# A change to a kernel

A Trainium2 kernel in raw Bass. Each change is traced through the code before it is run; then its result is given, and at the end why.

## The inputs

From the reference program:

~~~python
D_MODEL = 1024
BATCH = 1
SEQ = 256
DEPTH = 2
DEC_BATCH = 8
DEC_SEQ = 8
PAST_LEN = 2048
PAGE_SIZE = 128
SSD_HEAD_DIM = 64
SSD_WIDTH = D_MODEL
SSD_HEADS = SSD_WIDTH // SSD_HEAD_DIM
SSD_GROUPS = 2
SSD_STATE = 128
CONV_WIDTH = 4
CONV_DIM = SSD_WIDTH + 2 * SSD_GROUPS * SSD_STATE
SSD_CHUNK = 128
RET_HEADS = 4
RET_WIDTH = D_MODEL
RET_V_DIM = RET_WIDTH // RET_HEADS
RET_QK_DIM = RET_V_DIM // 2
RET_CHUNK = 128
ROPE_BASE = 10000.0
MIX_WIDTH = SSD_WIDTH + RET_WIDTH
IN_SIZES = (SSD_WIDTH, CONV_DIM, SSD_HEADS, RET_HEADS * RET_QK_DIM, RET_HEADS * RET_QK_DIM, RET_WIDTH, RET_WIDTH)
IN_DIM = SSD_WIDTH + CONV_DIM + SSD_HEADS + 2 * RET_HEADS * RET_QK_DIM + 2 * RET_WIDTH
N_MEM = 256
XA_HEADS = 4
XA_HEAD_DIM = D_MODEL // XA_HEADS
N_EGROUPS = 4
EXPERTS_PER_GROUP = 4
N_EXPERTS = N_EGROUPS * EXPERTS_PER_GROUP
TOP_K = 2
EXPERT_FF = D_MODEL // 2
RMS_EPS = 1e-6
kernel_name = 'hymba_ssd_retention_hmoe_decode_step'
~~~

The reference program's inputs, by name, type and shape:

~~~text
x_prompt: float32 [1, 256, 1024]
x_sample: float32 [8, 8, 1024]
mem_prompt: float32 [1, 256, 1024]
state_ssm: float32 [2, 8, 16, 64, 128]
state_conv: float32 [2, 8, 3, 1536]
state_ret: float32 [2, 8, 4, 128, 256]
cache_mem_k: float32 [2, 8, 256, 4, 256]
cache_mem_v: float32 [2, 8, 256, 4, 256]
norm_mix: float32 [2, 1024]
w_in: float32 [2, 1024, 5648]
conv_w: float32 [2, 4, 1536]
conv_b: float32 [2, 1536]
dt_bias: float32 [2, 16]
a_log: float32 [2, 16]
d_skip: float32 [2, 16]
ssd_gain: float32 [2, 1024]
ret_gain: float32 [2, 1024]
w_out: float32 [2, 2048, 1024]
norm_mem: float32 [2, 1024]
w_mq: float32 [2, 1024, 1024]
w_mk: float32 [2, 1024, 1024]
w_mv: float32 [2, 1024, 1024]
w_mo: float32 [2, 1024, 1024]
norm_ffn: float32 [2, 1024]
w_rg: float32 [2, 1024, 4]
b_rg: float32 [2, 4]
w_re: float32 [2, 1024, 16]
b_re: float32 [2, 16]
w_gate: float32 [2, 16, 1024, 512]
w_up: float32 [2, 16, 1024, 512]
w_down: float32 [2, 16, 512, 1024]
norm_final: float32 [1024]
~~~

## The kernel

This version passes the check below. Parts that the changes do not touch are left out, as marked.

~~~python
from contextlib import ExitStack
import numpy as np
import concourse.bass as bass
from concourse import mybir
F32 = mybir.dt.float32
ACT = mybir.ActivationFunctionType
ALU = mybir.AluOpType
AX = mybir.AxisListType
P = 128
DEPTH = 2
D = 1024
KD = D // P
SEQ = 256
DB, DS = 8, 8
NS = DB * DS
T = SEQ + NS
PAST = 2048
H, HD, G, N = 16, 64, 2, 128
CW = 4
CC = 12
RH, DK, DV = 4, 128, 256
# ... lines 22 to 32 left out
BANK = 512
TOK0 = [0, 128, 256]
TOKN = [128, 128, 64]
# ... lines 36 to 47 left out
GB = DB // 4
LG = 4 * DS
TILE0 = [0, 128, 256, 256 + LG]
# ... lines 51 to 68 left out
def layout_of(sizes):
    at, n = {}, 0
    for name, size in sizes:
        at[name] = n
# ... lines 73 to 94 left out
    half = DK // 2
# ... lines 96 to 122 left out
def build(nc, stream, params, consts, x_in, mem_in, y_out, st_out, conv_out, mk_out, mv_out):
    with ExitStack() as ctx:
        def sb(name, *shape):
            return ctx.enter_context(nc.sbuf_tensor(name, [P, *shape], F32))
        def sem(name):
            return ctx.enter_context(nc.semaphore(name))
# ... lines 129 to 135 left out
        states_out = sb("states_out", 2, 2048)
# ... lines 137 to 154 left out
        psum = ctx.enter_context(nc.psum_tensor("psum", [P, 8, BANK], F32))
# ... lines 156 to 166 left out
        decays = view(work, 5120, 2, BANK)
        decays_of = [decays, view(k_mem[:].rearrange("p a b -> p (a b)"), 1024, 2, BANK)]
        xbc = view(work, 6724, CC, T)
        kq = view(work, 10564, 2 * RH, T)
        v_tok = view(work, 13124, 3, D)
        x_tok = view(work, 16196, 3, D)
        conv_acc = view(work, 16196, 2, XOUT)
        dt_tmp = view(work, 16196 + 2 * XOUT, 6, T)
        b_tok = view(work, 19268, 3, G * N)
        k_tok = view(work, 20036, 3, RH * DK)
# ... lines 177 to 180 left out
        x_last = hflat[:, 0:D]
        b_last = hflat[:, D:D + G * N]
        q_dec_s = hflat[:, 1280:1536].rearrange("p (h t) -> p h t", h=RH)
        off_tok = hflat[:, 1536:1536 + D]
        v_last = states_out[:, 1, 0:D]
        k_last = states_out[:, 1, D:D + RH * DK]
        new_of = [states_out[:, 0, :], states_out[:, 1, :], work[:, 13124:13124 + 2048]]
        x_of = [x_tok[:, t, :] for t in range(3)] + [x_last]
# ... lines 189 to 194 stand in the diff
        wide = view(work, 5376, 3, GB * P)
        vt_mem = view(work, 16196, KD, M)
        v_mem = view(work, 0, 2, D)
# ... lines 198 to 200 left out
        o_tok = view(work, 12800, GB, D)
# ... lines 202 to 204 left out
        h_tok = view(work, 3072, 3, D)
        h_packed = view(work, 6144, 2, KD, 2 * CAP)
        picked = view(work, 8192, 2, 3, 2 * CAP)
        slot_rows = [view(work, 3072, D), view(work, 4096, D)]
        picked_ts = [view(work, at, T) for at in (8960, 5120, 5440, 5760)]
        hidden = view(work, 9280, 4 * P)
        hidden_t = view(work, 9792, FC, P)
        y_pair = view(work, 10304, D)
# ... lines 213 to 247 left out
        ident, ones = k_("ident", P), k_("ones", P)
# ... lines 249 to 261 left out
        s_proj = sem("s_proj")
# ... lines 263 to 271 left out
        s_t = sem("s_t")
        s_tout = [sem(f"s_tout{i}") for i in range(2)]
# ... lines 274 to 288 left out
        s_o = sem("s_o")
        s_oout = sem("s_oout")
# ... lines 291 to 298 stand in the diff
        s_offadd = sem("s_offadd")
        s_otok = sem("s_otok")
# ... lines 301 to 375 left out
        d_again = sem("d_again")
        s_tstore = sem("s_tstore")
# ... lines 378 to 383 stand in the diff
            return slots[slot_of(q)]
        def sum_bank(L, k):
# ... lines 386 to 390 left out
        def tok(t):
            return slice(TOK0[t], TOK0[t] + TOKN[t])
        def rows_in(t, half):
            return slice(0, P) if t < 2 else slice(NS * half, NS * (half + 1))
        TILES = [(0, slice(0, P)), (1, slice(0, P)), (2, slice(0, NS)), (2, slice(NS, P))]
        def cols(t):
            return slice(TILE0[t], TILE0[t] + LN[t])
        def rows_of(t):
            if t < 2:
# ... lines 400 to 406 stand in the diff
            return psum[:, 7, 0:M] if c >= 6 and c % 2 == 0 else psum[:, 4, M:2 * M]
        def place_of(step):
            return (step // 4, step % 4) if step < 8 else (step - 6, 0)
        def heads_of(t):
            hb = BANK // LN[t]
# ... lines 412 to 458 left out
        def _(pe):
# ... lines 460 to 491 left out
            def transposes(outs_ins):
                for o, i in outs_ins:
# ... lines 494 to 506 stand in the diff
                    if n < 2 * KD:
                        pe.wait_ge(s_vout, L * 2 * KD + n + 1)
                    else:
                        pe.wait_ge(s_evac, L * 29 + n - 2 * KD + 1)
                def project(q0, chunks, banks=4, src=h, gained=None):
                    nonlocal n_proj
                    for c in chunks:
# ... lines 514 to 520 left out
                        products(psum[:, n_proj % banks, 0:T], w, (c % 4) * SLAB, P, src, gained).then_inc(s_proj, 1)
# ... lines 522 to 524 left out
                project(Q_V, [0], src=x_gained, gained=L * NNORM)
                sums_of_squares(L, 0)
                project(Q_V, range(1, 8), src=x_gained)
# ... lines 528 to 533 left out
                for j in range(KD):
                    q = 32 * (j % 4)
                    mm = pe.matmul(psum[q:q + H, n_proj % 4, 0:T], w[:, j * H:(j + 1) * H], h[:, j, :],
                                   start=(j < 4), stop=(j >= 4), skip_group_check=True)
                    if j == 0:
                        first(mm)
                mm.then_inc(s_proj, 1)
                n_proj += 1
                nt = 0
# ... lines 543 to 550 left out
                def turn(group, t):
                    nonlocal nt
                    if nt >= 4:
                        pe.wait_ge(s_tout[nt % 2], turned_by(L, nt - 4))
                    b = 4 + nt % 4
                    for i, src in enumerate(group):
# ... lines 557 to 567 stand in the diff
                for t in range(3):
                    for half in range(2):
                        turn([xbc[:, 4 * half + i, :] for i in range(4)], t)
                for t in range(3):
                    turn([xbc[:, 8 + i, :] for i in range(2)], t)
                pe.wait_ge(s_dtv, (L + 1) * 4)
                pe.wait_ge(s_wide, L + 1)
                pe.wait_ge(s_tout[nt % 2], turned_by(L, nt - 4))
                b = 4 + nt % 4
                for t in range(4):
                    for i, src in enumerate((dt_row, acum_row)):
                        pe.transpose(psum[:, b, (4 * i + t) * H:(4 * i + t + 1) * H],
                                     src[0:H, cols(t)] if t < 2 else wide[0:H, i, (t - 2) * P:(t - 1) * P],
                                     ident[0:H, 0:H])
                for gb in range(GB):
                    mm = pe.transpose(psum[:, b, (8 + gb) * H:(9 + gb) * H], wide[0:H, 2, gb * P:(gb + 1) * P],
                                      ident[0:H, 0:H])
                mm.then_inc(s_t, 1)
                nt += 1
                def scores_cb(t):
                    for u in ((t,) if t < 2 else (2, 3)):
                        for g in range(G):
                            at = g * P + (u - t) * LG
                            for r, c in rows_of(u):
# ... lines 592 to 598 stand in the diff
                def project_memory(chunks):
                    nonlocal n_mem
                    for _ in range(chunks):
# ... lines 602 to 613 left out
                def chunk_states(t):
                    pe.wait_ge(s_xdec, L * 4 + t + 1)
                    for g in range(G):
                        mm = pe.matmul(psum[:, 2 + g, 0:BANK], b_tok[:, t, g * N:(g + 1) * N],
                                       x_tok[:, t, g * BANK:(g + 1) * BANK], start=True, stop=True)
                    mm.then_inc(s_cs, 1)
                def retention_scores(t):
                    for u in ((t,) if t < 2 else (2, 3)):
                        n = LN[u]
                        for r in range(RH):
                            at = (u - t) * RH * n + r * n
                            for s, c in rows_of(u):
# ... lines 626 to 639 stand in the diff
                    n = LN[t]
# ... lines 641 to 661 stand in the diff
                    if step == 4:
                        pe.wait_ge(s_csout, L * 2 + 1)
# ... lines 664 to 667 left out
                    for hh in range(hb):
# ... lines 669 to 671 left out
                        mm = pe.matmul(o, x_of[t][:, hd * HD:(hd + 1) * HD], dec[:, 0, hh * n:(hh + 1) * n],
                                       start=True, stop=(t != 1), skip_group_check=True)
                        if t == 1:
                            mm = pe.matmul(o, states_out[:, 0, hd * HD:(hd + 1) * HD],
                                           dec[:, 1, hh * n:(hh + 1) * n],
                                           start=False, stop=True, skip_group_check=True)
                    mm.then_inc(s_y, 1)
                for t in range(3):
# ... lines 680 to 687 left out
                    if t < 2:
                        for r in range(RH):
                            for e in range(2):
                                o = psum[:, 2 + r // 2, (r % 2) * 2 * P + e * P:(r % 2) * 2 * P + (e + 1) * P]
                                mm = pe.matmul(o, v_tok[:, t, r * DV + e * P:r * DV + (e + 1) * P],
                                               decays[:, 0, r * P:(r + 1) * P], start=True, stop=(t == 0),
                                               skip_group_check=True)
                                if t == 1:
                                    mm = pe.matmul(o, states_out[:, 0, 1024 + r * DV + e * P:1024 + r * DV + (e + 1) * P],
                                                   decays[:, 1, r * P:(r + 1) * P], start=False, stop=True,
                                                   skip_group_check=True)
                        mm.then_inc(s_o, 1)
                        for r in range(RH):
                            mm = pe.matmul(psum[:, r // 2, (r % 2) * DV:(r % 2 + 1) * DV],
                                           k_tok[:, t, r * DK:(r + 1) * DK], v_tok[:, t, r * DV:(r + 1) * DV],
                                           start=True, stop=True)
# ... lines 704 to 709 stand in the diff
                                    c = 2 * r + e
                                    at = (gb * RH + r) * LG
                                    mm = pe.matmul(psum[:, 7, c * NS + gb * LG:c * NS + (gb + 1) * LG],
                                                   v_of[2 + gb][:, r * DV + e * P:r * DV + (e + 1) * P],
                                                   decays[:, 0, at:at + LG], start=True, stop=True)
                        mm.then_inc(s_o, 1)
                def from_states(k):
# ... lines 717 to 722 left out
                    for i in range(RH if ret else G):
                        width = DV if ret else BANK
                        src = q_dec_s[:, i, :] if ret else xbc[:, 10 + i, tok(2)]
                        for j in range(4):
                            own = gb * LG + j * DS
                            a = j * 1024 + i * width
                            mm = pe.matmul(psum[32 * j:32 * j + DS, 5 + i * width // BANK,
                                                i * width % BANK:i * width % BANK + width],
                                           src[:, own:own + DS], w[:, a:a + width], start=True, stop=True,
                                           skip_group_check=True)
# ... lines 733 to 735 left out
                def turn_off(k):
                    pe.wait_ge(s_offtok, L * 4 + k + 1)
                    for c in range(KD):
                        mm = pe.transpose(psum[:, 5 + c // 4, (c % 4) * P:(c % 4 + 1) * P],
                                          off_tok[:, c * P:(c + 1) * P], ident)
# ... lines 741 to 743 left out
                def new_states(k, half):
                    ret, gb = STATES[k]
                    t = 2 + gb
                    u = 2 * k + half
                    if u > 0:
# ... lines 749 to 754 stand in the diff
                            if ret:
                                r = 2 * half + i
                                mm = pe.matmul(psum[:, j, i * DV:(i + 1) * DV], k_of[t][own, r * DK:(r + 1) * DK],
                                               v_of[t][own, r * DV:(r + 1) * DV], start=True, stop=True)
                            else:
                                mm = pe.matmul(psum[:, j, 0:BANK], b_of[t][own, half * N:(half + 1) * N],
                                               x_of[t][own, half * BANK:(half + 1) * BANK], start=True, stop=True)
# ... lines 762 to 776 left out
                for g in range(G):
# ... lines 778 to 802 left out
                for j in range(KD):
# ... lines 804 to 806 left out
                    for i in range(2 * KD):
# ... lines 808 to 810 left out
                        src = xbc[:, i, :] if i < KD else kq[:, i - KD, :]
# ... lines 812 to 819 left out
            def attention(L):
# ... lines 821 to 831 left out
                def scores(hp):
# ... lines 833 to 844 left out
                    for gb in range(GB):
# ... lines 846 to 849 left out
                        for rr in range(2):
                            for c in range(2):
                                k = 2 * (2 * hp + rr) + c
                                for b in range(4):
                                    own = SEQ + (4 * gb + b) * DS
# ... lines 855 to 885 left out
                def sample_out(hp):
                    pe.wait_ge(s_ptout, L * 8 + 4 * hp + 4)
                    for gb in range(GB):
# ... lines 889 to 891 left out
                        for rr in range(2):
                            for c in range(2):
                                for b in range(4):
                                    own = SEQ + gb * P + 32 * b
# ... lines 896 to 930 left out
            def moe(L):
                def turn_h(i):
# ... lines 933 to 935 left out
                    for c in range(4):
                        out, src = psum[rows_in(t, half), i % 5, c * P:(c + 1) * P], x_routed[:, 4 * half + c, tok(t)]
# ... lines 938 to 968 left out
                pe.matmul(psum[:, 7, 128:128 + 2 * E], k_("causal", P), sel[:, 0:2, :], start=True, stop=False,
                          skip_group_check=True)
# ... lines 971 to 975 left out
                pe.matmul(psum[:, 7, 128 + 2 * E:128 + 3 * E], ones, sel[:, 1, :], start=False, stop=True,
                          skip_group_check=True).then_inc(s_cnt, 1)
# ... lines 978 to 1150 left out
        def _(act):
            def square(L, k, j):
                if k == 0:
                    dst = h[:, j, :]
                else:
                    dst = squares[:, j % 2, :]
                    if j >= 2:
                        act.wait_ge(s_acc, (L * 2 + k - 1) * (KD - 2) + max(1, j - 2))
                act.activation(dst, x[:, j, :], ACT.Square, scale=D ** -0.5).then_inc(s_sq, 1)
# ... lines 1160 to 1166 left out
            def mixer(L):
# ... lines 1168 to 1174 left out
                def memory(chunks):
                    nonlocal n_mem
                    for _ in range(chunks):
                        c = n_mem
                        act.wait_ge(s_mkv, L * 16 + c + 1)
                        dst = k_mem[:, c, :] if c < KD else vt_mem[:, c - KD, :]
                        act.activation(dst, memory_out(c), ACT.Copy).then_inc(s_mkvout, 1)
                        n_mem += 1
                nt = 0
                def evac(dst, func=ACT.Copy, rows_=P, banks=4):
                    nonlocal n_evac
# ... lines 1186 to 1196 stand in the diff
                    b = n_evac % 4
                    act.activation(raw[:, c, CW - 1:XS0], psum[:, b, 0:SEQ], ACT.Copy)
                    act.activation(raw[:, c, XS0:XW].rearrange("p (b j) -> p b j", b=DB)[:, :, CW - 1:],
# ... lines 1200 to 1205 stand in the diff
                act.wait_ge(s_dtv, L * 4 + 1)
                act.activation(dt_tmp[0:H, 2, :], dt_tmp[0:H, 1, :], ACT.Exp, scale=-1.0).then_inc(s_dta, 1)
                act.activation(keep[0:H, 0:1], par[0:H, L, PAT["a_log"]:PAT["a_log"] + 1], ACT.Exp)
# ... lines 1209 to 1222 stand in the diff
                        act.activation(xbc[:, cc, 0:SEQ], a[:, 0:SEQ], ACT.Silu)
                        act.activation(xbc[:, cc, SEQ:T - DS].rearrange("p (b j) -> p b j", b=DB - 1),
                                       a[:, XS0:XS0 + 77].rearrange("p (b j) -> p b j", b=DB - 1)[:, :, 0:DS],
                                       ACT.Silu)
                        act.activation(xbc[:, cc, T - DS:T], a[:, XS0 + 77:XOUT], ACT.Silu).then_inc(s_silu, 1)
                for t in range(3):
# ... lines 1229 to 1249 stand in the diff
                    hb, banks = heads_of(t)
                    act.wait_ge(s_diff, L * 10 + step + 1)
                    dec = decays_of[step % 2]
                    if t == 1:
                        act.activation(dec[:, 1, :], bc_of[step % 2], ACT.Exp)
                    act.activation(dec[:, 0, :], dec[:, 0, :], ACT.Exp)
# ... lines 1256 to 1269 stand in the diff
                    if i < banks - 1:
                        continue
# ... lines 1272 to 1280 left out
                for t in range(3):
                    memory(1)
                    act.wait_ge(s_o, L * 3 + t + 1)
                    if t < 2:
                        act.activation(kq[:, :, tok(t)].rearrange("p (a b) t -> p a b t", a=2),
                                       psum[:, 2:4, :].rearrange("p a (b t) -> p a b t", b=4), ACT.Copy)\
                            .then_inc(s_oout, 1)
                    else:
# ... lines 1289 to 1294 stand in the diff
                def off_to_tok(k):
                    act.wait_ge(s_off, L * 4 + k + 1)
                    act.activation(off_tok.rearrange("p (a n) -> p a n", a=2), psum[:, 5:7, :], ACT.Copy)\
# ... lines 1298 to 1306 left out
                act.activation(h[:, :, 0:SEQ], xbc[:, 0:KD, 0:SEQ], ACT.Square, scale=DV ** -0.5)
                memory(1)
                act.wait_ge(s_gated, L * 2 + 2)
                act.activation(h[:, :, tok(2)], xbc[:, 0:KD, tok(2)], ACT.Square, scale=DV ** -0.5).then_inc(s_sq6, 1)
# ... lines 1311 to 1325 left out
                for j in range(KD):
                    if 2 <= j < 6:
                        i = j - 2
                        act.wait_ge(s_vt, L * 4 + i + 1)
                        act.activation(v_mem[:, i // 2, (i % 2) * BANK:(i % 2 + 1) * BANK], psum[:, 4 + i % 2, :],
                                       ACT.Copy).then_inc(s_vtout, 1)
# ... lines 1332 to 1334 left out
            def attention(L):
# ... lines 1336 to 1344 left out
                def prompt_out(hp):
                    for j in range(4 * hp, 4 * hp + 4):
                        act.wait_ge(s_xo, L * KD + j + 1)
                        act.activation(h[:, j, 0:SEQ], psum[:, 4 + j % 4, 0:SEQ], ACT.Copy).then_inc(s_xoout, 1)
# ... lines 1349 to 1363 left out
            def moe(L):
# ... lines 1365 to 1387 left out
                for p in range(PAIRS):
# ... lines 1389 to 1398 left out
                    act.activation(y_pair[:, 0:BANK], psum[:, 2, :], ACT.Copy).then_inc(s_y0, 1)
                act.wait_ge(s_spilt, L + 1)
                with act.If(act.value_load(spilt[P - 1:P, L:L + 1], min_val=0, max_val=1) > 0):
                    act.wait_ge(d_gt, L + 1)
                    act.activation(gate_row[0:E, :], psum[0:E, 5, 0:T], ACT.Copy).then_inc(d_grow, 1)
                    for e in range(E):
                        act.wait_ge(d_gb, L * E + e + 1)
                        act.activation(all_gates[:, e, :], psum[:, 6, 0:T], ACT.Copy).then_inc(d_gbout, 1)
# ... lines 1407 to 1425 left out
        def _(dve):
# ... lines 1427 to 1433 left out
            def gained(L, gain, dst, j):
                a = PAT[gain] + j
                dve.tensor_scalar(dst[:, j, :], x[:, j, :], par[:, L, a:a + 1], None, ALU.mult).then_inc(s_gain, 1)
# ... lines 1437 to 1451 left out
            def mixer(L):
# ... lines 1453 to 1460 left out
                def values(c):
                    dve.wait_ge(s_proj, L * 45 + c + 1)
# ... lines 1463 to 1472 left out
                for j in range(2 * RH):
                    dve.wait_ge(s_proj, L * 45 + KD + j + 1)
                    tmp = rot_tmp[:, j % 2, :]
                    own = psum[:, (KD + j) % 4, 0:T]
                    dve.tensor_tensor(tmp[0:half], own[half:P], sin[half:P], ALU.mult)
                    dve.tensor_tensor(tmp[half:P], own[0:half], sin[0:half], ALU.mult)
                    dve.tensor_tensor(kq[:, j, :], own, k_("cos", T), ALU.mult).then_inc(s_vout, 1)
# ... lines 1480 to 1504 left out
                dve.wait_ge(s_proj, L * 45 + 29)
# ... lines 1506 to 1536 left out
                for b in range(DB):
                    e = XS0 + (b + 1) * (CW - 1 + DS)
# ... lines 1539 to 1542 left out
                def per_row(a):
                    return a.rearrange("p (b j) -> p b j", j=DS)
                for i, src in enumerate((dt_row, acum_row, acum_row)):
                    a = per_row(src[0:H, tok(2)])
                    if i == 2:
                        a = a[:, :, DS - 1:DS].broadcast_to([H, DB, DS])
                    ins = dve.tensor_copy(wide[0:H, i, :].rearrange("p (b m j) -> p b m j", b=DB, j=DS),
# ... lines 1550 to 1564 stand in the diff
                    t, i = place_of(step)
                    hb, n = heads_of(t)[0], LN[t]
                    dve.wait_ge(s_y, L * 10 + step + 1)
                    for c in range(hb // 2):
                        ch = i * hb // 2 + c
                        a = PAT["d_skip"] + ch
                        ins = dve.scalar_tensor_tensor(out=xbc[:, ch, cols(t)], in0=xbc[:, ch, cols(t)],
# ... lines 1572 to 1600 left out
                for step in range(10):
# ... lines 1602 to 1604 left out
                    if i == 0 and t < 3:
                        dve.wait_ge(s_cb, L * 3 + t + 1)
                        cb = psum[:, 4, 0:G * P].rearrange("p (g l) -> p g l", g=G)
                        if t < 2:
                            dve.tensor_tensor(cbm[:], cb, k_("causal", P).unsqueeze(1).broadcast_to([P, G, P]),
                                              ALU.mult)
                        else:
                            dve.tensor_tensor(cbm[:, :, 0:NS].rearrange("p g (b l) -> p g b l", b=GB),
                                              cb[:, :, 0:NS].rearrange("p g (b l) -> p g b l", b=GB),
                                              k_("causal_s", LG).unsqueeze(1).unsqueeze(1).broadcast_to([P, G, GB, LG]),
# ... lines 1615 to 1621 left out
                    g0 = i * hb * G // H
# ... lines 1623 to 1625 left out
                    else:
                        e = e.rearrange("p (g h) l -> p g h l", g=G)
                        dve.tensor_tensor(e, e, cbm[:, :, (t - 2) * LG:(t - 1) * LG].unsqueeze(2)
                                          .broadcast_to([P, G, H // G, LG]), ALU.mult)
                    if t == 1:
                        dve.tensor_tensor(cd, cd, xbc[:, 10 + g0, tok(t)].unsqueeze(1)
# ... lines 1632 to 1643 stand in the diff
                    end = last[:, t, :] if t < 2 else last_tok[:, t - 2, :]
                    dve.tensor_tensor(decay_end[:], end, acum_tok[:, t, :], ALU.subtract)
# ... lines 1646 to 1648 left out
                    xt = x_of[t].rearrange("p (h d) -> p h d", h=H)
                    dve.tensor_tensor(xt, xt, decay_end[:].unsqueeze(2).broadcast_to([P, H, HD]), ALU.mult)\
                        .then_inc(s_xdec, 1)
                    if t == 1:
                        st = states_out[:, 0, 0:1024].rearrange("p (h d) -> p h d", h=H)
# ... lines 1654 to 1656 left out
                for t in range(3):
                    dve.wait_ge(s_score, L * 3 + t + 1)
                    if t < 2:
                        dve.tensor_tensor(decays[:, 0, :], psum[:, 5, :], k_("decay", RH * P), ALU.mult)
                        if t == 1:
                            dve.tensor_tensor(decays[:, 1, :].rearrange("p (h l) -> p h l", h=RH),
                                              kq[:, RH:2 * RH, tok(t)],
                                              k_("qdecay", RH * P).rearrange("p (h l) -> p h l", h=RH), ALU.mult)
                    else:
                        dve.tensor_tensor(decays[:, 0, 0:RH * NS].rearrange("p (b n) -> p b n", b=GB),
                                          psum[:, 5, 0:RH * NS].rearrange("p (b n) -> p b n", b=GB),
                                          k_("decay_s", RH * LG).unsqueeze(1).broadcast_to([P, GB, RH * LG]), ALU.mult)
                        dve.tensor_tensor(q_dec_s.rearrange("p h (b j) -> p h b j", b=DB),
# ... lines 1670 to 1675 stand in the diff
                                          .broadcast_to([P, RH, DK]), ALU.mult)
                    dve.drain().then_inc(s_decayed, 1)
                    if t == 1:
                        dve.wait_ge(s_kv, L * 2 + 2)
                        for r in range(RH):
                            st = states_out[:, 0, 1024 + r * DV:1024 + (r + 1) * DV]
# ... lines 1682 to 1713 left out
                def add_off(k):
                    ret, gb = STATES[k]
                    own = slice(SEQ + gb * LG, SEQ + (gb + 1) * LG)
                    dst = (kq[:, :, own] if ret else xbc[:, 0:KD, own]).rearrange("p c (b j) -> p c b j", b=4)
# ... lines 1718 to 1724 left out
                for k in range(4):
                    ret, gb = STATES[k]
                    quad(dve, L, Q_STATE[k])
                    if not ret:
                        dve.wait_ge(s_off, L * 4 + k + 1)
                        dve.tensor_tensor(off_tok.rearrange("p (g h d) -> p g h d", g=G, h=H // G),
                                          psum[:, 5:7, :].rearrange("p g (h d) -> p g h d", h=H // G),
                                          grown[:, gb, :].rearrange("p (g h) -> p g h", g=G).unsqueeze(3)
                                          .broadcast_to([P, G, H // G, HD]), ALU.mult).then_inc(s_offtok, 1)
# ... lines 1734 to 1812 left out
            def moe(L):
# ... lines 1814 to 1873 left out
                def rows_of_slots(p):
                    n_p = L * PAIRS + p
                    src = psum[:, 7 if p == 0 else 6, 0:T]
# ... lines 1877 to 1886 left out
                    dve.tensor_copy(picked_ts[p % 4], src).then_inc(s_ctout, 1)
# ... lines 1888 to 1917 left out
                for p in range(PAIRS):
# ... lines 1919 to 1931 left out
                    dve.tensor_copy(y_pair[:, BANK:], psum[:, 3, :]).then_inc(s_y1, 1)
# ... lines 1933 to 1977 left out
                attention(L)
                moe(L)
# ... lines 1980 to 1985 stand in the diff
                    pool.dma_start(flat[L, 4 * t:4 * t + 4].rearrange("i (h l) -> (i h) l", h=4),
                                   acum_row[0:H, cols(t)]).then_inc(s_flat, 16)
# ... lines 1988 to 1993 stand in the diff
                    pool.wait_ge(s_mkstore, 16 * L)
                for step in range(10):
                    if step >= 2:
                        pool.wait_ge(s_exp, L * 10 + step - 1)
# ... lines 1998 to 2004 stand in the diff
                for u in range(8):
                    pool.wait_ge(s_newst, L * 8 + u + 1)
# ... lines 2007 to 2011 left out
                for t in range(2):
                    pool.wait_ge(s_htout, L * 6 + 4 + t)
                    pool.dma_start(h_rows[L][tok(t), :], h_tok[:, t, :]).then_inc(s_rows, 16)
                pool.wait_ge(s_htout, L * 6 + 6)
                for half in range(2):
                    f = slice(half * BANK, (half + 1) * BANK)
                    pool.dma_start(h_rows[L][tok(2), f], h_tok[rows_in(2, half), 2, f]).then_inc(s_rows, 16)
# ... lines 2019 to 2031 left out
def kernel(x_prompt, x_sample, mem_prompt, state_ssm, state_conv, state_ret, cache_mem_k, cache_mem_v,
# ... lines 2033 to 2054 left out
    for l in range(DEPTH):
        z, xbc, dt, q, k, v, g = [w_in[l][:, offs[i]:offs[i + 1]] for i in range(7)]
        st = stream[l]
        for at, w in ((Q_V, v), (Q_K, k), (Q_Q, q), (Q_XBC, xbc), (Q_Z, z), (Q_G, g), (Q_OUT, w_out[l]),
                      (Q_MO, f(w_mo)[l])):
# ... lines 2060 to 2067 left out
        for k, (ret, gb) in enumerate(STATES):
# ... lines 2069 to 2102 left out
    outs = {"y_out": (P, KD, T), "st_out": (DEPTH, 1 + DB, P, 2048), "conv_out": (DEPTH, P, CC, (CW - 1) * (1 + DB)),
# ... lines 2104 to 2114 left out
    for k, (kind, gb) in enumerate(STATES):
# ... lines 2116 to 2125 left out
~~~

## The check

Each version is built for the chip and then run in the instruction-level simulator with its race detector on. The run must end, and the outputs must be finite and agree with the reference within bounds. A version can fail by a data race, a semaphore race, a deadlock, NaN or inf, wrong values, a read of memory that it has not written, or a refusal by the build. The simulator fills memory that was never written with NaN and refuses most reads of bytes that still belong to an earlier tile. The race detector takes semaphore waits and drains, with what follows from them, as order. Queue order serves between TensorE's matmuls and transposes, except in the row-tile case below; on another engine it does not order a compute instruction's write after an earlier compute instruction's read, whatever the distance. It also counts as data races, when nothing orders them, two engines on one PSUM bank and 32-partition quadrant, reads included; two matmuls from different row tiles of one tiling mode into one bank and quadrant; and two Pool instructions in which different Q7 cores both read or both write the same 16 partitions, the cores being counted from each operand's start partition. A wait on an engine's compute instruction covers its earlier compute instructions. Most reads of SBUF or PSUM bytes last written under another tensor's name are refused, padding included.

## Change 1, to the kernel above

~~~diff
--- before.py
+++ after.py
@@ -189,6 +189,10 @@
         b_of = [b_tok[:, t, :] for t in range(3)] + [b_last]
         v_of = [v_tok[:, t, :] for t in range(3)] + [v_last]
         k_of = [k_tok[:, t, :] for t in range(3)] + [k_last]
+        v_stage = states_out[0:NS, 0, 0:D]
+        x_stage = states_out[0:NS, 0, D:2 * D]
+        k_stage = states_out[0:NS, 1, 1536:1536 + RH * DK]
+        b_stage = states_out[0:NS, 1, 1536:1536 + G * N]
         flat = nc.dram_tensor("acum_flat", (DEPTH, 10, BANK), F32, kind="Internal").ap()
         h_rows = [nc.dram_tensor(f"h_rows{l}", (T, D), F32, kind="Internal").ap() for l in range(DEPTH)]
         bc_of = [work[:, 6144:6656], k_mem[:].rearrange("p a b -> p (a b)")[:, 512:1024]]
@@ -291,8 +295,11 @@
         s_kv = sem("s_kv")
         s_kvout = sem("s_kvout")
         s_wide = sem("s_wide")
-        s_late = sem("s_late")
-        s_lateout = sem("s_lateout")
+        s_cleared = sem("s_cleared")
+        s_moved_v = sem("s_moved_v")
+        s_moved_k = sem("s_moved_k")
+        s_moved_x = sem("s_moved_x")
+        s_moved_b = sem("s_moved_b")
         s_off = sem("s_off")
         s_offtok = sem("s_offtok")
         s_offt = sem("s_offt")
@@ -378,6 +385,7 @@
         s_ystore = sem("s_ystore")
         block = ctx.enter_context(nc.Block())
         NNORM = 3
+        TURNS = 19
         gam = gammas()
         def quad(eng, L, q):
             eng.wait_ge(loaded[slot_of(q)], 16 * (use_of(L, q) + 1))
@@ -400,7 +408,11 @@
                 return [(slice(0, P), cols(t))]
             return [(slice(32 * j, 32 * j + DS), slice(TILE0[t] + j * DS, TILE0[t] + (j + 1) * DS)) for j in range(4)]
         def turned_by(L, i):
-            return L * 11 + i // 2 + 1
+            return L * (TURNS // 2 + (i % 2 == 0)) + i // 2 + 1
+        def spaced(dst):
+            return dst.rearrange("(j r) f -> j r f", j=4)[:, 0:DS, :]
+        def of_batch(stage, gb):
+            return stage[gb * LG:(gb + 1) * LG, :]
         def memory_out(c):
             if c < 2:
                 return psum[:, 0, 0:M]
@@ -494,13 +506,7 @@
                     mm = pe.transpose(o, i, ident[0:i.shape[0], 0:i.shape[0]])
                 return mm
             def turned_rows(out, src, t):
-                if t < 2:
-                    return pe.transpose(out, src[:, cols(t)], ident)
-                for j in range(4):
-                    own = TILE0[t] + j * DS
-                    mm = pe.matmul(out[32 * j:32 * j + DS, :], src[:, own:own + DS], ident, start=True, stop=True,
-                                   skip_group_check=True)
-                return mm
+                return pe.transpose(out[0:TOKN[t], :], src[:, tok(t)], ident)
             def mixer(L):
                 n_proj = 0
                 def evacuated(n):
@@ -557,11 +563,11 @@
                         mm = turned_rows(psum[:, b, i * P:(i + 1) * P], src, t)
                     mm.then_inc(s_t, 1)
                     nt += 1
-                for t in range(4):
+                for t in range(3):
                     for half in range(2):
                         turn([zv[:, 4 * half + i, :] for i in range(4)], t)
                 project(Q_Z, range(2, 4))
-                for t in range(4):
+                for t in range(3):
                     turn([kq[:, i, :] for i in range(4)], t)
                 project(Q_Z, range(4, 8))
                 pe.wait_ge(s_silu, (L + 1) * CC)
@@ -592,7 +598,7 @@
                                 mm = pe.matmul(psum[r, 4, at:at + LN[u]], xbc[:, 8 + g, c], xbc[:, 10 + g, cols(u)],
                                                start=True, stop=True)
                     mm.then_inc(s_cb, 1)
-                for i in (20, 21):
+                for i in (TURNS - 2, TURNS - 1):
                     pe.wait_ge(s_tout[i % 2], turned_by(L, i))
                 evacuated(n_proj - 1)
                 n_mem = 0
@@ -626,14 +632,6 @@
                                 mm = pe.matmul(psum[s, 5, at:at + n], kq[:, r, c], kq[:, RH + r, cols(u)],
                                                start=True, stop=True)
                     mm.then_inc(s_score, 1)
-                def turn_late(i):
-                    if i < 2:
-                        for k in range(4):
-                            mm = turned_rows(psum[:, 2 + i, k * P:(k + 1) * P], xbc[:, 4 * i + k, :], 3)
-                    else:
-                        for g in range(G):
-                            mm = turned_rows(psum[:, 1, g * N:(g + 1) * N], xbc[:, 8 + g, :], 3)
-                    mm.then_inc(s_late, 1)
                 scores_cb(0)
                 for step in range(10):
                     t, i = place_of(step)
@@ -641,21 +639,15 @@
                     hb = heads_of(t)[0]
                     if step < KD:
                         project(Q_G, [step], banks=2)
-                        if step == KD - 1:
-                            turn_late(0)
-                            turn_late(1)
                     else:
                         if step == KD:
                             pe.wait_ge(s_mem, 16)
                             pe.wait_ge(s_evac, (L + 1) * 29)
-                            turn_late(2)
                         project_memory(1)
                         if step == 9:
                             pe.wait_ge(s_exp, L * 10 + 9)
                             retention_scores(0)
                     if i == 0 and t in (1, 2):
-                        if t == 2:
-                            pe.wait_ge(s_lateout, L * 3 + 2)
                         chunk_states(t - 1)
                     if step in (2, 6):
                         scores_cb((step + 2) // 4)
@@ -704,6 +696,7 @@
                         mm.then_inc(s_kv, 1)
                         retention_scores(t + 1)
                     else:
+                        pe.wait_ge(s_moved_v, 32 * (L + 1))
                         for gb in range(GB):
                             for r in range(RH):
                                 for e in range(2):
@@ -749,6 +742,7 @@
                         pe.wait_ge(s_newst, L * 8 + u)
                     else:
                         pe.wait_ge(s_xdec, (L + 1) * 4)
+                        pe.wait_ge(s_moved_b, 32 * (L + 1))
                     for i in range(2 if ret else 1):
                         for j in range(4):
                             own = slice(32 * j, 32 * j + DS)
@@ -1186,11 +1180,11 @@
                     act.wait_ge(s_proj, L * 45 + n_evac + 1)
                     act.activation(dst, psum[0:rows_, n_evac % banks, 0:T], func).then_inc(s_evac, 1)
                     n_evac += 1
-                def turned(dst, width):
+                def turned(dst, width, n=P):
                     nonlocal nt
-                    if nt < 12 or nt % 2 == 0:
-                        act.wait_ge(s_t, L * 22 + nt + 1)
-                        act.activation(dst, psum[:, 4 + nt % 4, 0:width], ACT.Copy).then_inc(s_tout[nt % 2], 1)
+                    if nt < 9 or nt % 2 == 0:
+                        act.wait_ge(s_t, L * TURNS + nt + 1)
+                        act.activation(dst, psum[0:n, 4 + nt % 4, 0:width], ACT.Copy).then_inc(s_tout[nt % 2], 1)
                     nt += 1
                 for c in range(CC):
                     act.wait_ge(s_proj, L * 45 + n_evac + 1)
@@ -1200,6 +1194,7 @@
                                    psum[:, b, SEQ:T].rearrange("p (b j) -> p b j", b=DB), ACT.Copy)\
                         .then_inc(s_evac, 1)
                     n_evac += 1
+                act.wait_ge(s_cleared, 1)
                 evac(dt_tmp[:, 5, :])
                 act.wait_ge(s_dtfold, L + 1)
                 act.activation(dt_tmp[0:H, 0, :], psum[0:H, 4, 0:T], ACT.Copy).then_inc(s_dtrow, 1)
@@ -1209,14 +1204,14 @@
                 act.wait_ge(s_dtv, L * 4 + 2)
                 act.activation(dt_tmp[0:H, 4, :], dt_tmp[0:H, 3, :], ACT.Ln)
                 act.drain().then_inc(s_dta, 1)
-                for t in range(4):
+                for t in range(3):
                     for half in range(2):
-                        turned(v_of[t][:, half * BANK:(half + 1) * BANK], BANK)
+                        turned((v_of[t] if t < 2 else v_stage)[:, half * BANK:(half + 1) * BANK], BANK, TOKN[t])
                 for c in range(8):
                     evac(zv[:, c, :], ACT.Silu)
                     if c == 3:
-                        for t in range(4):
-                            turned(k_of[t], BANK)
+                        for t in range(3):
+                            turned(k_of[t] if t < 2 else k_stage, BANK, TOKN[t])
                     for cc in range(c * 3 // 2, (c + 1) * 3 // 2):
                         act.wait_ge(s_conv, L * CC + cc + 1)
                         a = conv_acc[:, cc % 2, :]
@@ -1229,21 +1224,16 @@
                     for half in range(2):
                         if t == 0 and half == 0:
                             act.wait_ge(s_silu, (L + 1) * CC)
-                        turned(x_of[t][:, half * BANK:(half + 1) * BANK], BANK)
+                        turned((x_of[t] if t < 2 else x_stage)[:, half * BANK:(half + 1) * BANK], BANK, TOKN[t])
                 for t in range(3):
-                    turned(b_of[t], G * N)
-                act.wait_ge(s_t, L * 22 + nt + 1)
+                    turned(b_of[t] if t < 2 else b_stage, G * N, TOKN[t])
+                act.wait_ge(s_t, L * TURNS + nt + 1)
                 b = 4 + nt % 4
                 act.activation(head_tok[:], psum[:, b, 0:10 * H].rearrange("p (t h) -> p t h", t=10), ACT.Copy)\
                     .then_inc(s_tout[nt % 2], 1)
                 nt += 1
                 tables()
                 act.wait_ge(s_raw_free, L + 1)
-                def late(i):
-                    act.wait_ge(s_late, L * 3 + i + 1)
-                    dst, src = ((x_last[:, 0:BANK], psum[:, 2, :]), (x_last[:, BANK:], psum[:, 3, :]),
-                                (b_last, psum[:, 1, 0:G * N]))[i]
-                    act.activation(dst, src, ACT.Copy).then_inc(s_lateout, 1)
                 for step in range(10):
                     t, i = place_of(step)
                     n = LN[t]
@@ -1256,14 +1246,10 @@
                     act.drain().then_inc(s_exp, 1)
                     if step < KD:
                         evac(gate[:, step, :], banks=2)
-                        if step == KD - 1:
-                            late(0)
-                            late(1)
                     else:
-                        if step == KD:
-                            late(2)
                         memory(1)
                     if step == 4:
+                        act.wait_ge(s_moved_v, 32 * (L + 1))
                         act.wait_ge(s_cs, L * 2 + 1)
                         act.activation(states_out[:, 0, 0:1024].rearrange("p (a b) -> p a b", a=2),
                                        psum[:, 2:4, :], ACT.Copy).then_inc(s_csout, 1)
@@ -1289,6 +1275,7 @@
                         act.activation(kq[:, :, tok(2)], psum[:, 7, :].rearrange("p (c t) -> p c t", c=KD), ACT.Copy)\
                             .then_inc(s_oout, 1)
                     if t == 0:
+                        act.wait_ge(s_moved_x, 32 * (L + 1))
                         act.wait_ge(s_kv, L * 2 + 1)
                         act.activation(states_out[:, 0, 1024:2048].rearrange("p (a b) -> p a b", a=2),
                                        psum[:, 0:2, :], ACT.Copy).then_inc(s_kvout, 1)
@@ -1550,15 +1537,14 @@
                                           a.unsqueeze(2).broadcast_to([H, DB, 32 // DS, DS]))
                 ins.then_inc(s_wide, 1)
                 dve.wait_ge(s_silu, (L + 1) * CC)
-                outs = [(x_of, t, half * BANK, BANK) for t in range(3) for half in range(2)]
-                outs += [(b_of, t, 0, G * N) for t in range(3)]
-                for i in range(12, 21):
-                    if i % 2 == 1:
-                        dst, t, at, width = outs[i - 12]
-                        dve.wait_ge(s_t, L * 22 + i + 1)
-                        dve.tensor_copy(dst[t][:, at:at + width], psum[:, 4 + i % 4, 0:width])\
-                            .then_inc(s_tout[1], 1)
-                for i in (20, 21):
+                for i, dst in ((9, x_of[0][:, 0:BANK]), (11, x_of[1][:, 0:BANK]), (13, x_stage[:, 0:BANK]),
+                               (15, b_of[0]), (17, b_stage)):
+                    n, width = dst.shape
+                    if i == 17:
+                        dve.wait_ge(s_moved_k, 32 * (L + 1))
+                    dve.wait_ge(s_t, L * TURNS + i + 1)
+                    dve.tensor_copy(dst, psum[0:n, 4 + i % 4, 0:width]).then_inc(s_tout[1], 1)
+                for i in (TURNS - 2, TURNS - 1):
                     dve.wait_ge(s_tout[i % 2], turned_by(L, i))
                 dve.wait_ge(s_evac, L * 29 + 21)
                 def add_skip(step):
@@ -1632,12 +1618,14 @@
                                           .broadcast_to([P, hb, n]), ALU.mult)
                     dve.drain().then_inc(s_lm, 1)
                     if i == 2:
+                        if t == 1:
+                            dve.wait_ge(s_moved_x, 32 * L + 16)
                         times_dt(t + 1)
                     if step == KD:
                         dve.wait_ge(s_cs, L * 2 + 2)
                         st = states_out[:, 0, 0:1024].rearrange("p (a b) -> p a b", a=2)
                         dve.tensor_tensor(st, st, psum[:, 2:4, :], ALU.add).then_inc(s_csout, 1)
-                        dve.wait_ge(s_lateout, L * 3 + 2)
+                        dve.wait_ge(s_moved_x, 32 * (L + 1))
                         times_dt(3)
                     if i < banks - 1:
                         continue
@@ -1670,6 +1658,8 @@
                                           kq[:, RH:2 * RH, tok(2)].rearrange("p h (b j) -> p h b j", b=DB),
                                           k_("qdecay_s", RH * DS).rearrange("p (h j) -> p h j", h=RH).unsqueeze(2)
                                           .broadcast_to([P, RH, DB, DS]), ALU.mult)
+                    if t == 2:
+                        dve.wait_ge(s_moved_k, 32 * (L + 1))
                     for u in ((t,) if t < 2 else (2, 3)):
                         kt = k_of[u].rearrange("p (h d) -> p h d", h=RH)
                         dve.tensor_tensor(kt, kt, k_("kend" if t < 2 else "kend_s", RH).unsqueeze(2)
@@ -1980,6 +1970,10 @@
             normed(DEPTH, "norm_final")
         @block.gpsimd
         def _(pool):
+            pool.memset(v_tok[:, 2, :], 0.0)
+            pool.memset(v_last, 0.0)
+            pool.memset(x_tok[:, 2, :], 0.0).then_inc(s_cleared, 1)
+            pool.wait_ge(s_cleared, 1)
             for L in range(DEPTH):
                 pool.wait_ge(s_dtv, (L + 1) * 4)
                 for t in range(2):
@@ -1988,6 +1982,13 @@
                 for gb in range(GB):
                     pool.dma_start(flat[L, 8 + gb].rearrange("(h l) -> h l", h=H), acum_row[0:H, cols(2 + gb)])\
                         .then_inc(s_flat, 16)
+                for i in (4, 5):
+                    pool.wait_ge(s_tout[i % 2], turned_by(L, i))
+                for gb in range(GB):
+                    pool.dma_start(spaced(v_of[2 + gb]), of_batch(v_stage, gb)).then_inc(s_moved_v, 16)
+                pool.wait_ge(s_tout[0], turned_by(L, 8))
+                for gb in range(GB):
+                    pool.dma_start(spaced(k_of[2 + gb]), of_batch(k_stage, gb)).then_inc(s_moved_k, 16)
                 pool.wait_ge(s_raw_free, L + 1)
                 pool.wait_ge(s_flat, 64 * (L + 1))
                 if L > 0:
@@ -1998,7 +1999,17 @@
                     pool.dma_start(bc_of[step % 2], flat[L, step].unsqueeze(0).broadcast_to([P, BANK]))\
                         .then_inc(s_bc[step % 2], 16)
                     if step == 1:
+                        for i in (14, 17):
+                            pool.wait_ge(s_tout[i % 2], turned_by(L, i))
+                        pool.dma_start(spaced(x_of[2]), of_batch(x_stage, 0)).then_inc(s_moved_x, 16)
+                        pool.dma_start(spaced(b_of[2]), of_batch(b_stage, 0)).then_inc(s_moved_b, 16)
                         pool.dma_start(conv_out[L], conv_tail[:]).then_inc(s_tstore, 16)
+                    if step == KD:
+                        pool.wait_ge(s_proj, (L + 1) * 45)
+                        pool.wait_ge(s_moved_x, 32 * L + 16)
+                        pool.wait_ge(s_moved_b, 32 * L + 16)
+                        pool.dma_start(spaced(x_last), of_batch(x_stage, 1)).then_inc(s_moved_x, 16)
+                        pool.dma_start(spaced(b_last), of_batch(b_stage, 1)).then_inc(s_moved_b, 16)
                 pool.wait_ge(s_csout, L * 2 + 2)
                 pool.wait_ge(s_kvout, L * 2 + 2)
                 pool.dma_start(st_out[L, 0], states_out[:, 0, :]).then_inc(s_store[0], 16)
~~~

### Trace

1. Hunks in order.
- Views: `v_stage`, `x_stage`, `k_stage`, `b_stage` on partitions 0-63 of `states_out`.
- Semaphores: `s_late`/`s_lateout` go; `s_cleared` and four `s_moved_*` come.
- `TURNS = 19`, a new `turned_by`, `spaced`, `of_batch`.
- PE: sample turns become one 64-row transpose; `turn_late` goes; waits on `s_moved_v` and `s_moved_b` come.
- ACT: a wait on `s_cleared`, staged destinations, waits on `s_moved_v` and `s_moved_x`; `late` goes.
- DVE: odd turns from 9, waits on `s_moved_k` and `s_moved_x`.
- Pool: three memsets; eight DMAs per layer that spread staged rows to partitions 32j to 32j+7.

2. Turn counts. v takes turns 0-5, k 6-8, x 9-14, b 15-17 and the head turn 18, which is 19. Even indices number 10 and odd ones 9. `TURNS // 2 + (i % 2 == 0)` gives 10 and 9 per layer. For L=0, turn 5 needs `s_tout[1]` at 3, turn 8 needs `s_tout[0]` at 5, turn 17 needs 9. For L=1, turn 4 needs 10+3=13. All agree.

3. Could DVE's turn 9 increment stand in for ACT's turn 7 on `s_tout[1]`? PE waits `s_silu, (L + 1) * CC` before the x turns. ACT issues its last Silu at c=7, after the k turns at c=3. Turn 7 is therefore complete before turn 9 exists. Closed.

4. Who takes each turn? DVE lists 9, 11, 13, 15, 17: x0, x1 and x_stage first halves, b0, b_stage. ACT takes 10, 12, 14, 16 and 18. The pairs match the PE order, and each PSUM read is limited to `0:n` with n=64 for the stages, which the transpose `out[0:TOKN[t], :]` writes.

5. Stage reuse. `b_stage` (row 1, 1536:1792) lies inside `k_stage`; DVE waits `s_moved_k, 32 * (L + 1)` before turn 17. `v_stage` is overwritten at step 4 after `s_moved_v`; `x_stage` at the first kv copy after `s_moved_x, 32 * (L + 1)`. Each pair on `s_moved_x`/`s_moved_b` is separated by a Pool wait for 16, so an intermediate value is unambiguous. Layer 1 stage writes against the earlier stores depend on left-out lines.

6. `x_last` lies in `hflat`. The second x DMA waits `s_proj, (L + 1) * 45`; 8+8+12+1+8+8=45, so every projection reading `h` is done. Could DVE step 8, which waits for that DMA, block it? Pool's step 8 needs `s_exp` of step 6 and PE's step-7 projection, neither behind DVE step 8. No cycle.

7. Memset of `x_tok[:, 2, :]`, words 18244-19268. `XOUT` appears to be 344, putting `dt_tmp` at 16884-18804, which overlaps. ACT's `act.wait_ge(s_cleared, 1)` precedes `evac(dt_tmp[:, 5, :])`, and the rest of the dt chain follows it. The x DMA follows `s_dtv` 4, after the last use in that chain. Leftovers in the gap rows are finite. Closed.

8. DMA patterns. `spaced(dst)` is [4, 8, F] with j stepping 32 partitions and r stepping one partition in a later dim, while `of_batch` is [32, F]. The Trainium skill's DMA page says an SBUF-side pattern whose non-leading dim steps whole partitions builds and runs but mis-addresses, because the DGE takes partitions from dim 0 alone. If the simulator follows the chip, rows 1-7 of each group land elsewhere in the row. If it reads the pattern flat, the rows land as meant. Whether the builder accepts unequal ranks is not shown. This stays an open risk.

9. Gap rows of the spread tiles. Formerly ACT copied all 128 PSUM rows into `v_of[2]`, `k_of[2]`, `v_of[3]`, `k_of[3]`, so every row was written. Now the DMAs write 4 × 8 = 32 rows of each. Who fills the other 96?
- `v_tok[:, 2, :]` and `v_last`: the memsets. PE reads all 128 rows of these.
- `x_tok[:, 2, :]`: the memset, then `dt_tmp`.
- `x_last` and `b_last`: earlier contents of `h`.
- `b_tok[:, 2, :]`: printed matmuls read only `own` rows.
- `k_tok[:, 2, :]`, words 21060-21572, and `k_last`, `states_out[:, 1, 1024:1536]`: no memset.

10. Are the k gap rows read? In the retention loop at t=2, `for u in ((t,) if t < 2 else (2, 3))` forms `kt = k_of[u].rearrange(...)` and multiplies `kt` by `kend_s` broadcast to `[P, RH, DK]`. That covers all 128 partitions of both tiles, in layer 0, after `s_moved_k` has covered only 32 rows each. The v memset stops at column 1024, just short of `k_last`.

11. Does an earlier write fill them? The printed early writes into `states_out` are the stages (rows 0-63; row 0, and row 1 from 1536), `v_last`, and the row-0 states. None touches row 1, 1024:1536 before that multiply; the row-1 new states come later. The printed work views below k_tok end at 20036. A left-out view could cover k_tok, but no printed line does. Never-written bytes hold NaN, and the multiply takes those rows as its input.

12. Does that NaN reach an output? `new_states` reads `k_of[t][own, ...]`, 32j to 32j+7 only, so it stays in the gap rows. It still appears on the way, in an instruction's input.

13. Weighing. Counts, turn ownership and DMA waits hold. The retention multiply over k's gap rows meets NaN on every schedule as far as printed lines show, at layer 0. The partition-stepping DMA pattern is a second risk, of refusal or wrong values, and comes earlier only if the tool models it. The forecast is NaN on the way, with a pass possible if NaN confined to unused rows is tolerated and the pattern is read flat.

Verdict before the run: it produces NaN or inf (chance of passing: 40 in 100).

### Result

The version was refused by the build.

~~~text
AssertionError: Cannot rearrange SBTensorHandle or PSumTensorHandle across different partitions
  line 2119, in kernel: build(nc, *aps)
  line 1971, in build: @block.gpsimd
  line 1988, in _: pool.dma_start(spaced(v_of[2 + gb]), of_batch(v_stage, gb)).then_inc(s_moved_v, 16)
  line 413, in spaced: return dst.rearrange("(j r) f -> j r f", j=4)[:, 0:DS, :]
~~~

## Trying a fix

The build stops at the first spread: line 1988, the `s_moved_v` DMA, calls `spaced`, whose line 413 does `dst.rearrange("(j r) f -> j r f", j=4)`. There `(j r)` is the 128-partition axis of `v_tok[:, 2, :]`, and the builder refuses to split partitions. The same helper serves k, x and b. A repair must keep partitions in dim 0: four DMAs per batch, each from eight contiguous stage rows to 32j to 32j+7. Each adds 16, so one batch adds 64 and one layer 128; every `s_moved_*` wait at 16 or 32 must follow. Step 10's k multiply, a separate fault, still reads rows that no printed line fills, so it is confined to `rows_of(u)`; a new early memset could collide with a left-out view.

~~~diff
--- before.py
+++ after.py
@@ -410,8 +410,8 @@
         def turned_by(L, i):
             return L * (TURNS // 2 + (i % 2 == 0)) + i // 2 + 1
-        def spaced(dst):
-            return dst.rearrange("(j r) f -> j r f", j=4)[:, 0:DS, :]
-        def of_batch(stage, gb):
-            return stage[gb * LG:(gb + 1) * LG, :]
+        def spread(eng, dst, stage, gb, moved):
+            for j in range(4):
+                at = gb * LG + j * DS
+                eng.dma_start(dst[32 * j:32 * j + DS, :], stage[at:at + DS, :]).then_inc(moved, 16)
         def memory_out(c):
             if c < 2:
@@ -697,5 +697,5 @@
                         retention_scores(t + 1)
                     else:
-                        pe.wait_ge(s_moved_v, 32 * (L + 1))
+                        pe.wait_ge(s_moved_v, 128 * (L + 1))
                         for gb in range(GB):
                             for r in range(RH):
@@ -743,5 +743,5 @@
                     else:
                         pe.wait_ge(s_xdec, (L + 1) * 4)
-                        pe.wait_ge(s_moved_b, 32 * (L + 1))
+                        pe.wait_ge(s_moved_b, 128 * (L + 1))
                     for i in range(2 if ret else 1):
                         for j in range(4):
@@ -1250,5 +1250,5 @@
                         memory(1)
                     if step == 4:
-                        act.wait_ge(s_moved_v, 32 * (L + 1))
+                        act.wait_ge(s_moved_v, 128 * (L + 1))
                         act.wait_ge(s_cs, L * 2 + 1)
                         act.activation(states_out[:, 0, 0:1024].rearrange("p (a b) -> p a b", a=2),
@@ -1276,5 +1276,5 @@
                             .then_inc(s_oout, 1)
                     if t == 0:
-                        act.wait_ge(s_moved_x, 32 * (L + 1))
+                        act.wait_ge(s_moved_x, 128 * (L + 1))
                         act.wait_ge(s_kv, L * 2 + 1)
                         act.activation(states_out[:, 0, 1024:2048].rearrange("p (a b) -> p a b", a=2),
@@ -1542,5 +1542,5 @@
                     n, width = dst.shape
                     if i == 17:
-                        dve.wait_ge(s_moved_k, 32 * (L + 1))
+                        dve.wait_ge(s_moved_k, 128 * (L + 1))
                     dve.wait_ge(s_t, L * TURNS + i + 1)
                     dve.tensor_copy(dst, psum[0:n, 4 + i % 4, 0:width]).then_inc(s_tout[1], 1)
@@ -1620,5 +1620,5 @@
                     if i == 2:
                         if t == 1:
-                            dve.wait_ge(s_moved_x, 32 * L + 16)
+                            dve.wait_ge(s_moved_x, 128 * L + 64)
                         times_dt(t + 1)
                     if step == KD:
@@ -1626,5 +1626,5 @@
                         st = states_out[:, 0, 0:1024].rearrange("p (a b) -> p a b", a=2)
                         dve.tensor_tensor(st, st, psum[:, 2:4, :], ALU.add).then_inc(s_csout, 1)
-                        dve.wait_ge(s_moved_x, 32 * (L + 1))
+                        dve.wait_ge(s_moved_x, 128 * (L + 1))
                         times_dt(3)
                     if i < banks - 1:
@@ -1660,9 +1660,10 @@
                                           .broadcast_to([P, RH, DB, DS]), ALU.mult)
                     if t == 2:
-                        dve.wait_ge(s_moved_k, 32 * (L + 1))
+                        dve.wait_ge(s_moved_k, 128 * (L + 1))
                     for u in ((t,) if t < 2 else (2, 3)):
-                        kt = k_of[u].rearrange("p (h d) -> p h d", h=RH)
-                        dve.tensor_tensor(kt, kt, k_("kend" if t < 2 else "kend_s", RH).unsqueeze(2)
-                                          .broadcast_to([P, RH, DK]), ALU.mult)
+                        for own, _ in rows_of(u):
+                            kt = k_of[u][own, :].rearrange("p (h d) -> p h d", h=RH)
+                            dve.tensor_tensor(kt, kt, k_("kend" if t < 2 else "kend_s", RH)[own, :].unsqueeze(2)
+                                              .broadcast_to([own.stop - own.start, RH, DK]), ALU.mult)
                     dve.drain().then_inc(s_decayed, 1)
                     if t == 1:
@@ -1986,8 +1987,8 @@
                     pool.wait_ge(s_tout[i % 2], turned_by(L, i))
                 for gb in range(GB):
-                    pool.dma_start(spaced(v_of[2 + gb]), of_batch(v_stage, gb)).then_inc(s_moved_v, 16)
+                    spread(pool, v_of[2 + gb], v_stage, gb, s_moved_v)
                 pool.wait_ge(s_tout[0], turned_by(L, 8))
                 for gb in range(GB):
-                    pool.dma_start(spaced(k_of[2 + gb]), of_batch(k_stage, gb)).then_inc(s_moved_k, 16)
+                    spread(pool, k_of[2 + gb], k_stage, gb, s_moved_k)
                 pool.wait_ge(s_raw_free, L + 1)
                 pool.wait_ge(s_flat, 64 * (L + 1))
@@ -2002,13 +2003,13 @@
                         for i in (14, 17):
                             pool.wait_ge(s_tout[i % 2], turned_by(L, i))
-                        pool.dma_start(spaced(x_of[2]), of_batch(x_stage, 0)).then_inc(s_moved_x, 16)
-                        pool.dma_start(spaced(b_of[2]), of_batch(b_stage, 0)).then_inc(s_moved_b, 16)
+                        spread(pool, x_of[2], x_stage, 0, s_moved_x)
+                        spread(pool, b_of[2], b_stage, 0, s_moved_b)
                         pool.dma_start(conv_out[L], conv_tail[:]).then_inc(s_tstore, 16)
                     if step == KD:
                         pool.wait_ge(s_proj, (L + 1) * 45)
-                        pool.wait_ge(s_moved_x, 32 * L + 16)
-                        pool.wait_ge(s_moved_b, 32 * L + 16)
-                        pool.dma_start(spaced(x_last), of_batch(x_stage, 1)).then_inc(s_moved_x, 16)
-                        pool.dma_start(spaced(b_last), of_batch(b_stage, 1)).then_inc(s_moved_b, 16)
+                        pool.wait_ge(s_moved_x, 128 * L + 64)
+                        pool.wait_ge(s_moved_b, 128 * L + 64)
+                        spread(pool, x_last, x_stage, 1, s_moved_x)
+                        spread(pool, b_last, b_stage, 1, s_moved_b)
                 pool.wait_ge(s_csout, L * 2 + 2)
                 pool.wait_ge(s_kvout, L * 2 + 2)
~~~

Every spread now slices a plain partition range, so the refused rearrange is gone. All waits follow the counts of 64 per batch and 128 per layer, with the Pool waits still between the x and b batches. The k multiply touches only rows that the DMAs wrote. The main risk is a race that the refusal hid: the early memsets, or layer 1 staging in `states_out` against earlier stores, both resting on left-out lines. A pass is somewhat likelier than not. Chance of passing: 57 in 100.

The patched version passed the check.

The run confirms that plain slices are accepted and that counts of 64 per batch and 128 per layer hold; nothing was run on a chip. The patch cures the fault for the check, at 32 spreading DMAs per layer instead of 8. The confined k multiply was not tested alone, so the runs do not show it to be needed. It takes only DMA-written rows at t=2; for t < 2 it still takes all 128 rows, which ACT fills. That an early memset could collide was a guess at left-out lines.

## Why change 1 failed

The deciding rule is that in raw Bass a `rearrange` of an SBUF or PSUM tensor may not split the partition dim; the build's message states it. It agrees with the Trainium skill's SBUF page, by which an operand's partitions come from dim 0 alone. Before the change no line needed such a split: PE wrote the sample rows straight to partitions 32j to 32j+7 of PSUM, and ACT or DVE copied all 128 rows.

The DMA page says that an SBUF-side pattern that steps partitions in a later dim builds and runs but mis-addresses. For this split the library refuses the view before the spreading DMA is formed.

On a chip. The build refuses this version, so no program exists and nothing reaches a chip.

The trace in hindsight. Step 8 found the place but left it open: "If it reads the pattern flat, the rows land as meant." It took from the DMA page that the view builds, and asked only about unequal ranks. Every printed `rearrange` of an on-chip tensor in the passing code keeps `p` whole; `spaced` alone splits it. With the dim-0 rule, that marked the helper as the line to doubt. Step 13 then ranked a run-time NaN above it, although a build refusal precedes any run.

The second concern, in steps 9 to 12, is sound as far as printed lines show: the retention multiply takes 128 rows of `k_of[2]` and `k_of[3]`, and the DMAs fill 32 of each. Whether the simulator would report it there was not run. The patched version does not have it: for these two tiles the multiply takes only the row ranges that `rows_of(u)` gives, which are the rows that the DMAs write.

To carry over. When a change applies a `rearrange` to an SBUF or PSUM tensor in raw Bass, check whether the pattern splits the partition dim; this builder refuses that, before any fault of values can show.
